# Gated pooling mixer followed by stick-breaking attention and gated residuals

A Trainium2 kernel in Tile, and a series of changes to it. Each change is traced through the code, then its result is given.

The kernel runs 2048 tokens in four chunks of 512. A generator, `stream`, emits the mixer, projection and output matmuls, while the main loop emits the attention slots through `front`, `turn` and `gather` and advances the stream by a set number of steps per half-turn. Weights pass through four `io` slots into nine `wpair` tiles, split into a high and a low float32r half, and PE accumulates three products in PSUM. A small clock, `after` and `pass_time`, places splits and stores later in the program. Tile's dependencies order readers and writers, and `tc.keep_in_program_order` pins chosen instructions to their place on their engine.

## The inputs

The reference program's inputs, by name, type and shape:

~~~text
x: float32 [1, 2048, 1024]
p: float32 [2, 1, 2048, 256]
a_norm: float32 [1, 1024]
a_w_in: float32 [1, 1024, 2048]
a_w_group: float32 [1, 4, 256, 256]
a_scale: float32 [1, 1024]
a_w_out: float32 [1, 1024, 1024]
kv_norm: float32 [1024]
w_kv: float32 [1024, 2048]
k_norm: float32 [64]
b_norm: float32 [1, 1024]
b_w_in: float32 [1, 1024, 2048]
b_q_norm: float32 [1, 64]
b_w_out: float32 [1, 1024, 1024]
ple_w: float32 [2, 256, 1024]
ple_gate_w: float32 [2, 1024, 1024]
~~~

## The kernel

This version passes the check below.

~~~python
import heapq
from collections import deque
from contextlib import ExitStack
import concourse.bass as bass
import concourse.tile as tile
from concourse import mybir
from concourse._compat import with_exitstack
from concourse.masks import make_identity
F32 = mybir.dt.float32
F32R = mybir.dt.float32r
AF = mybir.ActivationFunctionType
ALU = mybir.AluOpType
AX = mybir.AxisListType
P = 128
D = 1024
S = 2048
KT = D // P
NH = 16
HD = 64
W5 = 512
WB = 256
NSUB = S // W5
EPS = 1e-6
WIN = (2, 4, 8, 16)
HALO = 16
UNITS = 9
LAG_T, LAG_G = 3, 4
def f(ap):
    return ap.bitcast(F32)
@with_exitstack
def trunk_kernel(ctx, tc, x, p, a_norm, wu_t, wz_a, w_group, a_scale, a_w_out, kv_norm, w_kv,
                 k_norm, b_norm, b_w_q, b_w_z, b_q_norm, b_w_out, ple_a, ple_b, gate_a, gate_b, out):
    nc = tc.nc
    V, A, G = nc.vector, nc.scalar, nc.gpsimd
    state = {"solo": True, "boot": True, "hold": False, "turn": 0, "lo": 0, "since": 0, "until": 0, "next": 0}
    class T:
        @staticmethod
        def matmul(*a, **k):
            return held_in_order(nc.tensor.matmul(*a, **k))
        @staticmethod
        def transpose(*a, **k):
            return held_in_order(nc.tensor.transpose(*a, **k))
    def held_in_order(ins):
        return tc.keep_in_program_order(ins) if state["hold"] else ins
    waiting = []
    time = {"now": 0, "seq": 0}
    def after(n, do):
        heapq.heappush(waiting, (time["now"] + n, time["seq"], do))
        time["seq"] += 1
    def store(n, **k):
        after(n, lambda: nc.sync.dma_start(**k))
    def late(n, *todo):
        def do():
            for op in todo:
                tc.keep_in_program_order(op())
        after(n, do)
    def pass_time(n=1):
        time["now"] += n
        while waiting and waiting[0][0] <= time["now"]:
            heapq.heappop(waiting)[2]()
    def timed(gen):
        for _ in gen:
            pass_time()
            yield
    cp = ctx.enter_context(tc.tile_pool(name="cp", bufs=1))
    dram = ctx.enter_context(tc.tile_pool(name="dram", bufs=1, space=bass.MemoryType.DRAM))
    ident = cp.tile([P, P], F32, name="ident")
    make_identity(nc, ident)
    ones = cp.tile([P, 1], F32, name="ones")
    V.memset(ones, 1.0)
    floor = cp.tile([P, W5], F32, name="floor")
    V.memset(floor, 0.0)
    G.affine_select(out=floor[:, W5 - P :], in_=floor[:, W5 - P :], pattern=[[-1, P]], compare_op=ALU.is_gt,
                    fill=1.0, base=0, channel_multiplier=1)
    neghalf = cp.tile([P, 8], F32, name="neghalf")
    V.memset(neghalf, -0.5)
    rcnt = cp.tile([P, 4, HALO], F32, name="rcnt")
    for g, w in enumerate(WIN):
        V.memset(rcnt[:, g, :], 1.0 / w)
        for i in range(w - 1):
            V.memset(rcnt[:, g, i : i + 1], 1.0 / (i + 1))
    g_a = cp.tile([P, KT], F32, name="g_a")
    gains = cp.tile([P, 3 * KT], F32, name="gains")
    g_s, g_b, g_kv = (gains[:, i * KT : (i + 1) * KT] for i in range(3))
    gqk = cp.tile([P, 1], F32, name="gqk")
    gs = cp.tile([P, 2], F32, name="gs")
    halo = [[cp.tile([P, HALO], F32, name=f"halo{o}_{i}") for i in range(2)] for o in range(KT)]
    for o in range(KT):
        V.memset(halo[o][0], 0.0)
    def scratch(name, shape):
        return dram.tile(shape, F32, name=name)
    x2d = [[scratch(f"x2d{s}_{o}", [P, W5]) for o in range(KT)] for s in range(NSUB)]
    zd = [[scratch(f"zd{s}_{o}", [P, W5]) for o in range(KT)] for s in range(NSUB)]
    od = [[scratch(f"od{s}_{o}", [P, 2, W5]) for o in range(KT)] for s in range(NSUB)]
    qd = [[scratch(f"qd{s}_{h}", [2, HD, W5]) for h in range(NH)] for s in range(NSUB)]
    kd = [[scratch(f"kd{s}_{h}", [2, HD, W5]) for h in range(NH)] for s in range(NSUB)]
    vd = [[scratch(f"vd{s}_{b}", [8, P, 4, P]) for b in range(2)] for s in range(NSUB)]
    vraw = [scratch(f"vraw{b}", [S, W5]) for b in range(2)]
    pool = ctx.enter_context(tc.tile_pool(name="pool", bufs=2))
    psum = ctx.enter_context(tc.tile_pool(name="psum", bufs=2, space=bass.MemoryType.PSUM))
    def flat(tag, bufs, dt=F32):
        return lambda nm, dt=dt: pool.tile([P, W5], dt, tag=tag, name=nm, bufs=bufs)
    io = flat("io", 4)
    tmp_ = lambda nm: pool.tile([P, HALO + W5], F32, tag="tmp", name=nm, bufs=6)
    tmp = lambda nm: tmp_(nm)[:, 0:W5]
    row = flat("row", 6)
    keyt = flat("kk", 2, F32R)
    valt = flat("vv", 2, F32R)
    qryt = flat("q", 4, F32R)
    ppt = flat("pp", 8)
    pair = lambda nm: pool.tile([P, 2, W5], F32R, tag="act", name=nm, bufs=16)
    t4 = lambda nm: pool.tile([P, 2, W5], F32R, tag="t4", name=nm, bufs=4)
    att = lambda nm: pool.tile([P, 2, W5], F32R, tag="at", name=nm, bufs=3)
    def bank(tag, nm):
        return psum.tile([P, W5], F32, tag=tag, name=nm)
    def dense():
        if not state["solo"]:
            return bank("psd", "psd")
        state["turn"] += 1
        return bank(("psd", "psl", "pso")[state["turn"] % 3], "psd")
    def turned():
        return bank("psa", "pst").rearrange("q (j t) -> q j t", j=4)
    def rsqrt_mean(out_ap, ss, n, tag):
        w = ss.shape[-1]
        ms = pool.tile([P, w], F32, tag=tag + "ms", name="ms")
        G.tensor_scalar(out=ms, in0=ss, scalar1=1.0 / n, scalar2=EPS, op0=ALU.mult, op1=ALU.add)
        G.tensor_tensor(out=out_ap, in0=ms, in1=neghalf[:, 0:w], op=ALU.pow)
    def booted(ins):
        if state["boot"]:
            tc.keep_in_program_order(ins)
    def split(pr, src, lo, n=0):
        high = lambda: A.copy(out=pr[:, 0], in_=src)
        low = lambda: lo.tensor_tensor(out=pr[:, 1], in0=src, in1=f(pr[:, 0]), op=ALU.subtract)
        if n and not state["solo"]:
            late(n, high, low)
        else:
            high()
            low()
    once = {}
    plan = []
    later = []
    wq = {"out": 0, "back": 0, "cap": 1}
    held = deque()
    def put_split(pr, raw, kts, gain):
        if gain is None:
            A.copy(out=pr[:, 0], in_=raw)
            state["lo"] += 1
            (G if state["lo"] % 3 and not state["boot"] else V).tensor_tensor(out=pr[:, 1], in0=raw, in1=f(pr[:, 0]), op=ALU.subtract)
            return
        for i, kt in enumerate(kts):
            g = gain[:, kt : kt + 1]
            booted(A.activation(out=pr[:, 0, i], in_=raw[:, i], func=AF.Identity, scale=g))
            booted(V.scalar_tensor_tensor(out=pr[:, 1, i], in0=raw[:, i], scalar=g, in1=f(pr[:, 0, i]),
                                          op0=ALU.mult, op1=ALU.subtract))
    def unit(key, src, kts, n, gain, keep):
        kk = len(kts)
        pr = pool.tile([P, 2, kk, n], F32R, tag="wpair", name="wpair", bufs=UNITS)
        if key in once:
            nc.sync.dma_start(out=f(pr), in_=once[key])
            return pr, kts
        raw = io("wraw").rearrange("q (k n) -> q k n", k=kk)
        booted(nc.sync.dma_start(out=raw, in_=src[:, kts[0] : kts[-1] + 1]))
        def finish():
            put_split(pr, raw, kts, gain)
            if keep:
                store(70, out=once[key], in_=f(pr))
        if keep:
            once[key] = scratch(f"once{len(once)}", [P, 2, kk, n])
        if state["boot"]:
            later.append(finish)
        else:
            finish()
        return pr, kts
    def pump():
        while wq["out"] < len(plan) and wq["out"] - wq["back"] < wq["cap"]:
            key, src, kts, n, gain, keep = plan[wq["out"]]
            if src is None and (key not in once or wq["out"] < first_chunk):
                return
            held.append(unit(key, src, kts, n, gain, keep))
            wq["out"] += 1
    def take(n):
        pump()
        return [held.popleft() for _ in range(n)]
    def give_back():
        wq["back"] += 1
        pump()
    PAIRS = [(0, 1), (2, 3), (4, 5), (6, 7)]
    def plan_block(nm, src, b, gain=None, keep=False, order=PAIRS):
        for kts in order:
            plan.append(((nm, b, kts), None if src is None else src[b], kts, WB, gain, keep))
    def plan_wide(nm, src, b, gain, keep):
        for kt in range(KT):
            plan.append(((nm, b, kt), src[b], (kt,), W5, gain, keep))
    def plan_kvq(s, b):
        keep = s >= b
        plan_wide("q", b_w_q, b, g_b, keep)
        plan_wide("k", w_kv, b, g_kv, keep)
        plan_wide("v", w_kv, 2 + b, g_kv, keep)
    def plan_group(g):
        plan.append((("wg", g), w_group[g], (0, 1), WB, None, False))
    def plan_post():
        for b in range(4):
            plan_block("bo", b_w_out, b)
        for b in range(4):
            plan_block("bg", gate_b, b)
            plan_block("bl", ple_b, b, order=PAIRS[:1])
    for s in range(NSUB):
        for g in (3, 2, 1, 0):
            if s == 0:
                plan_group(g)
            plan_block("za", wz_a, g, g_a, True)
            plan_block("wf", None, g)
        for b in range(4):
            plan_block("ao", a_w_out, b, keep=True, order=PAIRS[::-1])
        for b in range(4):
            plan_block("ag", gate_a, b, keep=True)
            plan_block("al", ple_a, b, keep=True, order=PAIRS[:1])
        if s:
            plan_kvq(s, 0)
        for b in range(4):
            plan_block("zb", b_w_z, b, g_b, True)
        if not s:
            plan_kvq(s, 0)
        plan_kvq(s, 1)
        if s == 0:
            first_chunk = len(plan)
    for c in range(NSUB):
        plan_post()
    def product(ps, us, acts, c0, back):
        n = len(acts)
        i = 0
        for u, kts in us:
            for e, kt in enumerate(kts):
                hi, lo = (u[:, l, e, c0 : c0 + P] for l in range(2))
                T.matmul(ps, hi, acts[kt][:, 0], start=(i == 0), stop=False)
                yield
                T.matmul(ps, hi, acts[kt][:, 1], start=False, stop=False)
                yield
                i += 1
                T.matmul(ps, lo, acts[kt][:, 0], start=False, stop=(i == n))
                if back and e == len(kts) - 1:
                    give_back()
                yield
    def product2(pss, us, acts):
        n = sum(len(kts) for _, kts in us)
        i = [0, 0]
        for part, back in ((us[:-1], False), (us[-1:], True)):
            for k in range(2):
                for u, kts in part:
                    for e, kt in enumerate(kts):
                        hi, lo = (u[:, l, e, k * P : k * P + P] for l in range(2))
                        T.matmul(pss[k], hi, acts[kt][:, 0], start=(i[k] == 0), stop=False)
                        yield
                        T.matmul(pss[k], hi, acts[kt][:, 1], start=False, stop=False)
                        yield
                        i[k] += 1
                        T.matmul(pss[k], lo, acts[kt][:, 0], start=False, stop=(i[k] == n))
                        yield
        for _ in us:
            give_back()
    maps = {}
    def fold_load(g):
        raws = {}
        for h in range(2):
            for c in range(2):
                raws[c, h] = io("uraw")
                nc.sync.dma_start(out=raws[c, h], in_=wu_t[2 * g + c, :, h * W5 : (h + 1) * W5])
        fold_split(g, raws)
    def fold_split(g, raws):
        parts = maps[g] = {}
        for h in range(2):
            for c in range(2):
                hi, lo = ppt("uh", F32R), ppt("ul", F32R)
                booted(A.copy(out=hi, in_=raws[c, h]))
                booted(V.tensor_tensor(out=lo, in0=raws[c, h], in1=f(hi), op=ALU.subtract))
                parts[c, h] = (hi, lo)
    def fold(g):
        parts = maps.pop(g)
        (wg, _), = take(1)
        for kts in PAIRS:
            ps = dense().rearrange("q (e n) -> q e n", e=2)
            for e, kt in enumerate(kts):
                ks = slice(kt % 4 * P, kt % 4 * P + P)
                for c in range(2):
                    for l, r in ((0, 0), (1, 0), (0, 1)):
                        T.matmul(ps[:, e], parts[c, kt // 4][l][:, ks], wg[:, r, c],
                                 start=(c == 0 and l == r), stop=(c == 1 and r == 1))
                        yield
            pr = pool.tile([P, 2, 2, WB], F32R, tag="wpair", name="wpair", bufs=UNITS)
            for e, kt in enumerate(kts):
                gn = g_a[:, kt : kt + 1]
                booted(A.activation(out=pr[:, 0, e], in_=ps[:, e], func=AF.Identity, scale=gn))
                booted(V.scalar_tensor_tensor(out=pr[:, 1, e], in0=ps[:, e], scalar=gn, in1=f(pr[:, 0, e]),
                                              op0=ALU.mult, op1=ALU.subtract))
            assert plan[wq["out"]][0] == ("wf", g, kts) and wq["out"] - wq["back"] < UNITS
            held.append((pr, kts))
            wq["out"] += 1
            d = once["wf", g, kts] = scratch(f"wf{g}_{kts[0]}", [P, 2, 2, WB])
            store(60, out=d, in_=f(pr))
        give_back()
    def bcast(r, nm):
        ps = turned()
        for j in range(4):
            T.transpose(ps[:, j, :], r[:, j : j + 1].to_broadcast([P, P]), ident)
        rb = pool.tile([P, W5], F32, tag="rb", name="rb" + nm, bufs=2)
        A.copy(out=rb, in_=ps.rearrange("q j t -> q (j t)"))
        return rb
    def token_norm(total, nm):
        ps = turned()
        for j in range(4):
            T.matmul(ps[:, 0, j : j + 1], total[:, j * P : (j + 1) * P], ones, start=True, stop=True)
        return rooted(ps, nm)
    def rooted(ps, nm):
        ss = pool.tile([P, 4], F32, tag="ss" + nm, name="ss")
        A.copy(out=ss, in_=ps[:, 0, 0:4])
        r = pool.tile([P, 4], F32, tag="r" + nm, name="r")
        rsqrt_mean(r, ss, D, nm)
        return r
    def gather_squares(ck, nm, o, src):
        if o == 0:
            ck[nm] = pool.tile([P, W5], F32, tag="acc", name="acc", bufs=1)
            A.activation(out=ck[nm], in_=src, func=AF.Square)
            return
        sq = tmp("sq")
        A.activation(out=sq, in_=src, func=AF.Square)
        G.tensor_tensor(out=ck[nm], in0=ck[nm], in1=sq, op=ALU.add)
    chunk = [{} for _ in range(NSUB)]
    first_x, first_u = [], {}
    def load_first():
        two = [t4("u0") for _ in range(2)]
        for h in range(2):
            for c in range(2):
                first_u[c, h] = f(two[h])[:, c]
                ins = (nc.scalar if c else nc.sync).dma_start(out=first_u[c, h],
                                                             in_=wu_t[6 + c, :, h * W5 : (h + 1) * W5])
                if not c:
                    booted(ins)
            if h == 0:
                pump()
        nc.scalar.dma_start(out=g_a, in_=a_norm)
        for o in range(KT):
            xin = (qryt, ppt, keyt, valt)[(0, 2, 0, 3, 0, 2, 0, 3)[o]]("xin", F32)
            ins = (nc.scalar if o == 1 else nc.sync).dma_start(out=xin, in_=x[o * P : (o + 1) * P, 0:W5])
            if o != 1:
                booted(ins)
            first_x.append(xin)
            if o in (3, 5, 7):
                wq["cap"] += 1
                pump()
        wq["cap"] = UNITS
        pump()
    def cast_first(os):
        for o in os:
            pr = pair("xp")
            booted(A.copy(out=pr[:, 0], in_=first_x[o]))
            booted(V.tensor_tensor(out=pr[:, 1], in0=first_x[o], in1=f(pr[:, 0]), op=ALU.subtract))
            chunk[0].setdefault("x", []).append(pr)
    def square_first(i):
        if i == 0:
            chunk[0]["sums"] = turned()
        sq = tmp("sq")
        booted(A.activation(out=sq, in_=first_x[i], func=AF.Square))
        for j in range(4):
            T.matmul(chunk[0]["sums"][:, 0, j : j + 1], sq[:, j * P : (j + 1) * P], ones,
                     start=(i + j == 0), stop=(i == KT - 1 and j == 3))
    def root_first():
        chunk[0]["r1"] = rooted(chunk[0].pop("sums"), "x")
    def norm_first():
        chunk[0]["rb1"] = bcast(chunk[0].pop("r1"), "x")
    def warm():
        ps = bank("pso", "warm")
        for _ in range(3):
            T.matmul(ps, ident, floor, start=True, stop=True)
    def boot():
        state["hold"] = True
        load_first()
        warm()
        later.pop(0)()
        fold_split(3, first_u)
        run = fold(3)
        def folds(n):
            for _ in range(n):
                next(run, None)
        cast_first(range(4))
        folds(13)
        later.pop(0)()
        cast_first((4, 5))
        later.pop(0)()
        cast_first((6, 7))
        later.pop(0)()
        later.pop(0)()
        folds(36)
        for dst, v in ((g_s, a_scale), (g_b, b_norm), (g_kv, kv_norm), (gs[:, 0:1], k_norm), (gs[:, 1:2], b_q_norm)):
            nc.sync.dma_start(out=dst, in_=v)
        booted(V.scalar_tensor_tensor(out=gqk, in0=gs[:, 1:2], scalar=HD ** -0.5, in1=gs[:, 0:1],
                                      op0=ALU.mult, op1=ALU.mult))
    def prep(s):
        ck = chunk[s]
        ck["x"] = []
        for o in range(KT):
            xin = io("xin")
            nc.sync.dma_start(out=xin, in_=x[o * P : (o + 1) * P, s * W5 : (s + 1) * W5])
            pr = pair("xp")
            split(pr, xin, G)
            ck["x"].append(pr)
            gather_squares(ck, "acc1", o, xin)
            yield
        r = token_norm(ck["acc1"], "x")
        yield
        ck["rb1"] = bcast(r, "x")
        yield
    def silu(ps, rb):
        zr, sg = tmp("zr"), tmp("sg")
        V.tensor_tensor(out=zr, in0=ps, in1=rb, op=ALU.mult)
        A.activation(out=sg, in_=zr, func=AF.Sigmoid)
        G.tensor_tensor(out=zr, in0=zr, in1=sg, op=ALU.mult)
        return zr
    def pooled(s, o, ps, zr):
        ck, g = chunk[s], o // 2
        win = WIN[g]
        ub, us = tmp_("ub"), tmp_("us")
        G.tensor_copy(out=ub[:, 0:HALO], in_=halo[o][s % 2])
        V.tensor_tensor(out=ub[:, HALO:], in0=ps, in1=ck["rb1"], op=ALU.mult)
        G.tensor_copy(out=halo[o][(s + 1) % 2], in_=ub[:, W5 : W5 + HALO])
        cur, lo, sh = ub, 0, 1
        while sh < win:
            lo += sh
            n = HALO + W5 - sh
            V.tensor_tensor(out=us[:, lo:][:, ::-1], in0=cur[:, lo:][:, ::-1], in1=cur[:, lo - sh : n][:, ::-1],
                            op=ALU.add)
            cur, sh = us, sh * 2
        if s == 0:
            t0 = pool.tile([P, HALO], F32, tag="t0", name="t0")
            V.tensor_tensor(out=t0, in0=us[:, HALO : 2 * HALO], in1=rcnt[:, g], op=ALU.mult)
        po = us[:, HALO:]
        V.scalar_tensor_tensor(out=po, in0=po, scalar=1.0 / win, in1=ub[:, HALO:], op0=ALU.mult, op1=ALU.subtract)
        if s == 0:
            V.tensor_tensor(out=po[:, 0:HALO], in0=t0, in1=ub[:, HALO : 2 * HALO], op=ALU.subtract)
        V.scalar_tensor_tensor(out=po, in0=po, scalar=g_s[:, o : o + 1], in1=zr, op0=ALU.mult, op1=ALU.mult)
        pr = pair("mp")
        split(pr, po, G if o > 1 else V, 10)
        ck["m"][o] = pr
    def hooked(gen, hooks):
        for n, _ in enumerate(gen):
            for h in hooks.get(n, ()):
                h()
            yield
    def mixer_first():
        ck = chunk[0]
        ck["m"] = {}
        us = take(4)
        pss = [dense(), dense()]
        yield from product(pss[0], us, ck["x"], 0, 0)
        hooks = {15 + 3 * i: [lambda i=i: square_first(i)] for i in range(3)}
        yield from hooked(product(pss[1], us, ck["x"], P, 1), hooks)
        us = take(4)
        zs = []
        hooks = {3 * i: [lambda i=i: square_first(3 + i)] for i in range(5)}
        hooks[12] += [root_first] + later
        later.clear()
        hooks |= {21: [norm_first], 22: [lambda: zs.extend(silu(ps, ck["rb1"]) for ps in pss)]}
        for k in range(2):
            ps = dense()
            yield from hooked(product(ps, us, ck["x"], k * P, k), {} if k else hooks)
            pooled(0, 6 + k, ps, zs[k])
        state["boot"] = state["hold"] = False
        fold_load(2)
        while later:
            later.pop(0)()
    def mixer(s):
        ck = chunk[s]
        if s == 0:
            yield from mixer_first()
        else:
            ck["m"] = {}
        for g in (3, 2, 1, 0)[s == 0 :]:
            if s == 0:
                yield from fold(g)
            us, zs = take(4), []
            for k in range(2):
                ps = dense()
                yield from product(ps, us, ck["x"], k * P, k)
                zs.append(silu(ps, ck["rb1"]))
            if s == 0 and g:
                fold_load(g - 1)
            us = take(4)
            for k in range(2):
                ps = dense()
                yield from product(ps, us, ck["x"], k * P, k)
                pooled(s, 2 * g + k, ps, zs[k])
    def out_steps(acts, residual):
        res, ahead = [], deque()
        def request(o):
            if o < KT:
                xr = io("xr")
                nc.sync.dma_start(out=xr, in_=residual(o))
                ahead.append(xr)
        request(0)
        request(1)
        for b in range(4):
            us = take(4)
            pss = [dense(), dense()] if b == 0 else []
            if pss:
                yield from product2(pss, us, acts)
            for k in range(2):
                if pss:
                    ps = pss[k]
                else:
                    ps = dense()
                    yield from product(ps, us, acts, k * P, k)
                xr = ahead.popleft()
                request(2 * b + k + 2)
                V.tensor_tensor(out=xr, in0=ps, in1=xr, op=ALU.add)
                pr = pair("x1")
                split(pr, xr, V if k else G, 7)
                res.append(pr)
        return res
    def load_ple(l, c):
        ple = []
        for k in range(2):
            pin = io("pin")
            nc.sync.dma_start(out=pin, in_=p[l, k * P : (k + 1) * P, c * W5 : (c + 1) * W5])
            pr = pair("ple")
            split(pr, pin, V)
            ple.append(pr)
        return ple
    def gate_steps(x1, ple, put, ahead=lambda: None):
        for b in range(4):
            us, ul = take(4), take(1)
            if b == 1:
                ahead()
            pss = [dense(), dense()] if b == 0 else []
            if pss:
                yield from product2(pss, us, x1)
            for k in range(2):
                o = 2 * b + k
                xj = tmp("xj")
                G.tensor_tensor(out=xj, in0=f(x1[o][:, 0]), in1=f(x1[o][:, 1]), op=ALU.add)
                if pss:
                    ps = pss[k]
                else:
                    ps = dense()
                    yield from product(ps, us, x1, k * P, k)
                sg = tmp("sg")
                A.activation(out=sg, in_=ps, func=AF.Sigmoid)
                pl = dense()
                yield from product(pl, ul, ple, k * P, k)
                V.tensor_tensor(out=sg, in0=pl, in1=sg, op=ALU.mult)
                V.tensor_tensor(out=sg, in0=sg, in1=xj, op=ALU.add)
                put(o, sg)
    lag = []
    STEPS = []
    for j in (0, 2):
        STEPS += [(j, kt) for kt in range(4)]
        STEPS += [(j + i, kt + 4 * (1 - i)) for kt in range(4) for i in (1, 0)]
        STEPS += [(j + 1, kt) for kt in range(4, KT)]
    def kvq(s, kind, b):
        ck = chunk[s]
        us = take(KT)
        banks, early = {}, []
        for j, kt in STEPS:
            tk = slice(j * P, (j + 1) * P)
            if kt == 0:
                banks[j] = dense()
            u = us[kt][0]
            for xh, wh in ((0, 0), (1, 0), (0, 1)):
                T.matmul(banks[j], ck["x2"][kt][:, xh, tk], u[:, wh, 0], start=(kt == 0 and xh == wh),
                         stop=(kt == KT - 1 and wh == 1))
                if j == 3 and wh:
                    give_back()
                yield
            calm = state["solo"] or 7 <= state["since"] <= state["until"] - 3
            if lag and calm and time["now"] >= max(state["next"], lag[0][0]):
                lag.pop(0)[1]()
                state["next"] = time["now"] + 9
            if kt < KT - 1:
                continue
            done = [(j, banks.pop(j))]
            if "r2" not in ck:
                qs = row("qs")
                A.copy(out=qs, in_=done[0][1])
                early.append((j, qs))
                if j == 0:
                    continue
                ck["r2"] = token_norm(ck["acc2"], "y")
                done = early
            if kind == "v" and j == 3:
                while lag:
                    lag.pop(0)[1]()
            for i, ps in done:
                rj = ck["r2"][:, i : i + 1]
                (valued if kind == "v" else keyed)(s, kind, b, i, ps, rj)
    def valued(s, kind, b, j, ps, rj):
        vr = row("vr")
        A.activation(out=vr, in_=ps, func=AF.Identity, scale=rj)
        vs = tmp("vs")
        r0 = s * W5 + j * P
        store(6, out=vraw[b][r0 : r0 + P], in_=vr)
        def shifted():
            if r0:
                nc.sync.dma_start(out=vs, in_=vraw[b][r0 - 1 : r0 + P - 1])
                return
            V.memset(vs[0:1], 0.0)
            for lo, hi in ((0, 112), (112, P - 1)):
                nc.sync.dma_start(out=vs[lo + 1 : hi + 1], in_=vraw[b][lo:hi])
        after(16, shifted)
        after(38, lambda: differences(s, b, j, vr, vs))
    def differences(s, b, j, vr, vs):
        G.tensor_tensor(out=vs, in0=vs, in1=vr, op=ALU.subtract)
        vs = vs.rearrange("q (h d) -> q h d", d=HD)
        vv = t4("vv").rearrange("q l (h d) -> q (l h d)", d=HD).rearrange("q (h l d) -> q h l d", l=2, d=HD)
        late(10, lambda: A.copy(out=vv[:, :, 0, :], in_=vs),
             lambda: V.tensor_tensor(out=vv[:, :, 1, :], in0=vs, in1=f(vv[:, :, 0, :]), op=ALU.subtract))
        store(22, out=vd[s][b][:, :, j, :].rearrange("h q n -> q h n"),
              in_=f(vv).rearrange("q h e d -> q h (e d)"))
    def keyed(s, kind, b, j, ps, rj):
        qs = row("qs")
        q8 = qs.rearrange("q (h d) -> q h d", d=HD)
        A.activation(out=qs, in_=ps, func=AF.Identity, scale=rj)
        sq = tmp("sqq")
        A.activation(out=sq, in_=qs, func=AF.Square)
        ss = pool.tile([P, 8], F32, tag="ssq", name="ssq")
        rq = pool.tile([P, 8], F32, tag="rq", name="rq")
        V.tensor_reduce(out=ss, in_=sq.rearrange("q (h d) -> q h d", d=HD), op=ALU.add, axis=AX.X)
        rsqrt_mean(rq, ss, HD, "q")
        V.tensor_tensor(out=q8, in0=q8, in1=rq.unsqueeze(2).to_broadcast([P, 8, HD]), op=ALU.mult)
        rows = chunk[s].setdefault((kind, b), [])
        rows.append(qs)
        if j < 3:
            return
        def finish(m):
            pt = turned()
            for i in range(4):
                T.transpose(pt[:, i, :], rows[i][:, m * P : (m + 1) * P], ident)
            pt = pt.rearrange("q j t -> q (j t)")
            hl = t4("hl")
            A.activation(out=f(hl[:, 1]), in_=pt, func=AF.Identity, scale=1.0 if kind == "k" else gqk)
            A.copy(out=hl[:, 0], in_=f(hl[:, 1]))
            G.tensor_tensor(out=hl[:, 1], in0=f(hl[:, 1]), in1=f(hl[:, 0]), op=ALU.subtract)
            for e in range(2):
                store(18, out=(kd if kind == "k" else qd)[s][8 * b + 2 * m + e].rearrange("l d n -> d l n"),
                      in_=f(hl)[e * HD : (e + 1) * HD])
        for m in range(4):
            lag.append((time["now"] + 34, lambda m=m: finish(m)))
    def every(gen, n, side):
        i = 0
        for _ in gen:
            i += 1
            if i % n == 0:
                next(side, None)
            yield
    def put_x2(s):
        ck = chunk[s]
        ck["x2"] = []
        def put(o, t):
            store(12, out=x2d[s][o], in_=t)
            pr = pair("x2")
            split(pr, t, V, 5)
            ck["x2"].append(pr)
            gather_squares(ck, "acc2", o, t)
        return put
    def gate_z(s):
        ck = chunk[s]
        def put(o, zr):
            sg = tmp("sg")
            A.activation(out=sg, in_=zr, func=AF.Sigmoid)
            G.tensor_tensor(out=zr, in0=zr, in1=sg, op=ALU.mult)
            store(20, out=zd[s][o], in_=zr)
        first = []
        if "r2" in ck:
            ck["rb2"] = bcast(ck["r2"], "y")
        else:
            us = take(4)
            pss = [dense(), dense()]
            yield from product2(pss, us, ck["x2"])
            for k in range(2):
                zr = row("zr")
                A.copy(out=zr, in_=pss[k])
                first.append(zr)
            ck["r2"] = token_norm(ck["acc2"], "y")
        for b in range(1 if first else 0, 4):
            us = take(4)
            for k in range(2):
                o = 2 * b + k
                ps = dense()
                for i, _ in enumerate(product(ps, us, ck["x2"], k * P, k)):
                    if first and o == 2 and i == 20:
                        ck["rb2"] = bcast(ck["r2"], "y")
                    if first and o in (2, 3) and i == 21:
                        zr = first[o - 2]
                        V.tensor_tensor(out=zr, in0=zr, in1=ck["rb2"], op=ALU.mult)
                        put(o - 2, zr)
                    yield
                zr = tmp("zr")
                V.tensor_tensor(out=zr, in0=ps, in1=ck["rb2"], op=ALU.mult)
                put(o, zr)
    marks = set()
    def first_part(s):
        ck = chunk[s]
        yield from mixer(s)
        x1 = yield from out_steps(ck["m"], lambda o: x[o * P : (o + 1) * P, s * W5 : (s + 1) * W5])
        ple = load_ple(0, s)
        yield from gate_steps(x1, ple, put_x2(s))
        ck["side"] = prep(s + 1) if s + 1 < NSUB else iter(())
        if not s:
            yield from every(gate_z(s), 48, ck["side"])
        for kind in "qkv":
            yield from every(kvq(s, kind, 0), 48, ck["side"])
        after(60, lambda: marks.add((s, 0)))
        if s:
            yield from every(gate_z(s), 48, ck["side"])
    def second_part(s):
        ck = chunk[s]
        for kind in "qkv":
            if kind == "v" and s + 1 == NSUB:
                load_heads(0, KT)
            yield from every(kvq(s, kind, 1), 96, ck["side"])
        for _ in ck["side"]:
            pass
        after(60, lambda: marks.add((s, 1)))
    heads = {}
    def load_heads(c, n):
        og = heads.setdefault(c, [])
        for h2 in range(len(og), n):
            pr = last.get("pair") if (c, h2) == (NSUB - 1, KT - 1) else None
            if pr is None:
                pr = pair("og")
                nc.sync.dma_start(out=f(pr), in_=od[c][h2])
            og.append(pr)
    def post(c):
        load_heads(c, KT)
        x3 = yield from out_steps(heads[c], lambda o: x2d[c][o])
        ple = load_ple(1, c)
        ahead = (lambda: load_heads(c + 1, 6)) if c + 2 < NSUB else lambda: None
        yield from gate_steps(x3, ple, lambda o, t: store(
            14, out=out[o * P : (o + 1) * P, c * W5 : (c + 1) * W5], in_=t), ahead)
    def stream():
        yield from first_part(0)
        for c in range(NSUB):
            yield from second_part(c)
            if c < NSUB - 1:
                yield from first_part(c + 1)
        for c in range(NSUB - 1):
            yield from post(c)
    kept = []
    def keep(key, src, kts):
        raw = io("kraw").rearrange("q (k n) -> q k n", k=2)
        nc.sync.dma_start(out=raw, in_=src[:, kts[0] : kts[-1] + 1])
        pr = t4("kp").rearrange("q l (k n) -> q l k n", k=2)
        put_split(pr, raw, kts, None)
        d = once[key] = scratch(f"once{len(once)}", [P, 2, 2, WB])
        store(44, out=d, in_=f(pr))
    for b in range(4):
        for kts in PAIRS:
            kept.append((("bo", b, kts), b_w_out[b], kts))
            kept.append((("bg", b, kts), gate_b[b], kts))
        kept.append((("bl", b, PAIRS[0]), ple_b[b], PAIRS[0]))
    def load_q(c, h):
        qa, qb = qryt("qa"), qryt("qb")
        nc.sync.dma_start(out=f(qa), in_=qd[c][h].rearrange("l d n -> (l d) n"))
        left = [0, 1]
        def swap():
            while left:
                l = left.pop()
                tc.keep_in_program_order(A.copy(out=qb[(1 - l) * HD : (2 - l) * HD], in_=qa[l * HD : (l + 1) * HD]))
        return qa, qb, swap
    def load_k(kc, h):
        kk = keyt("kk")
        nc.sync.dma_start(out=f(kk), in_=kd[kc][h].rearrange("l d n -> (l d) n"))
        return kk
    def load_v(kc, h):
        vv = valt("vv").rearrange("q (k n) -> q k n", k=4)
        nc.sync.dma_start(out=f(vv), in_=vd[kc][h // 8][h % 8])
        return vv
    def load_ends(c, b):
        en = pool.tile([P, 4, 4], F32, tag="en", name="en")
        for j in range(4):
            nc.sync.dma_start(out=en[:, :, j], in_=vraw[b][c * W5 + j * P + P - 1].rearrange("(m q) -> q m", q=P))
        return en
    last = {}
    ends = {}
    def front(st, j):
        w = (j + 1) * P if st["diag"] else W5
        r0 = W5 - w
        ps = bank("psl", "psl")
        qs = slice(j * P, (j + 1) * P)
        (qa, qb, swap), kk = st["q"], st["k"]
        swap()
        T.matmul(ps[:, :w], qa[:, qs], kk[:, :w], start=True, stop=False)
        T.matmul(ps[:, :w], qb[:, qs], kk[:, :w], start=False, stop=True)
        pp = ppt("pp")
        A.activation(out=pp[:, r0:], in_=ps[:, :w], func=AF.Sigmoid, scale=-1.0)
        def scan():
            least = floor[:, r0:][:, ::-1] if st["diag"] else floor[:, 0:1].to_broadcast([P, w])
            V.tensor_tensor_scan(out=pp[:, r0:][:, ::-1], data0=pp[:, r0:][:, ::-1], data1=least,
                                 initial=1.0 if st["diag"] else st["carry"][j], op0=ALU.mult, op1=ALU.max)
            st["carry"][j] = pp[:, r0 : r0 + 1]
            st["a"].append((pp, r0))
        return scan
    def turn(st, kt):
        j0 = kt if st["diag"] else 0
        pt = bank("psa", "psa")
        for j in range(j0, 4):
            pp, r0 = st["a"][j]
            T.transpose(pt[:, j * P : (j + 1) * P], pp[:, r0 + kt * P : r0 + (kt + 1) * P], ident)
        at = att("at")
        cs = slice(j0 * P, W5)
        A.copy(out=at[:, 0, cs], in_=pt[:, cs])
        st["at"][kt] = at
        return lambda: V.tensor_tensor(out=at[:, 1, cs], in0=pt[:, cs], in1=f(at[:, 0, cs]), op=ALU.subtract)
    def gather(st, kt):
        cs = slice((kt if st["diag"] else 0) * P, W5)
        if st["diag"] and kt == 0:
            st["o"].append(bank("pso", "pso"))
        if st["last"] and kt == 1 and st["h"] % 2:
            st["zt"] = io("zt")
            nc.sync.dma_start(out=st["zt"], in_=zd[st["c"]][st["h"] // 2])
        po, at, vv = st["o"][0], st["at"].pop(kt), st["v"]
        T.matmul(po[:, cs], vv[:, kt, :], at[:, 0, cs], start=(st["diag"] and kt == 0), stop=False)
        T.matmul(po[:, cs], vv[:, kt, :], at[:, 1, cs], start=False, stop=(st["last"] and kt == 3))
        if st["last"] and kt == 3:
            half, os, c, h2 = st["h"] % 2, st["os"], st["c"], st["h"] // 2
            mine, other = slice(half * HD, (half + 1) * HD), slice((1 - half) * HD, (2 - half) * HD)
            A.copy(out=os[mine], in_=po[other])
            V.tensor_tensor(out=os[mine], in0=po[mine], in1=os[mine], op=ALU.add)
            if half:
                gated(c, h2, os, st["zt"])
    def gated(c, h2, os, zt):
        for j in range(4):
            js = slice(j * P, (j + 1) * P)
            A.activation(out=os[:, js], in_=os[:, js], func=AF.Identity, bias=ends[c, h2 // 4][:, h2 % 4, j : j + 1])
        G.tensor_tensor(out=os, in0=os, in1=zt, op=ALU.mult)
        pr = t4("op")
        split(pr, os, G)
        if (c, h2) == (NSUB - 1, KT - 1):
            last["pair"] = pr
        else:
            store(20, out=od[c][h2], in_=f(pr))
    slots = [(c, h, kc) for c in range(NSUB) for h in range(NH) for kc in range(c, -1, -1)]
    active, head = {}, {}
    run = timed(stream())
    def until(mark):
        while mark not in marks:
            next(run)
    queries = {}
    def begin(i):
        c, h, kc = slots[i]
        until((c, h // 8))
        if kc == c:
            if h % 8 == 0:
                ends[c, h // 8] = load_ends(c, h // 8)
            os = head["os"] if h % 2 else pool.tile([P, W5], F32, tag="os", name="os", bufs=2)
            head.clear()
            head.update(q=queries.pop((c, h), None) or load_q(c, h), carry=[None] * 4, o=[], os=os)
        active[i] = dict(head, c=c, h=h, k=load_k(kc, h), diag=kc == c, last=kc == 0, a=[], at={})
    def begin_v(i):
        c, h, kc = slots[i]
        active[i]["v"] = load_v(kc, h)
    def rate(i):
        c = slots[min(i, len(slots) - 1)][0]
        parts = 66 + (0, 0, -8, -5.5)[c]
        return (parts * 24.0) / (64 * (c + 1) - (5 if c < NSUB - 1 else 0))
    boot()
    until((0, 0))
    state["solo"], state["hold"] = False, True
    begin(0)
    for _ in range(44):
        next(run)
    owed = 0.0
    count = 0
    def fill(share):
        nonlocal owed, count
        owed += share
        state["since"], state["until"] = 0, int(owed)
        while owed >= 1.0:
            state["since"] += 1
            next(run, None)
            owed -= 1.0
            count += 1
            if count % 54 == 0 and kept and (1, 1) in marks:
                keep(*kept.pop(0))
    for n in range(2 * len(slots) + LAG_G + 1):
        i, j = divmod(n, 2)
        i2, j2 = divmod(n - LAG_T, 2)
        i3, j3 = divmod(n - LAG_G, 2)
        both = lambda h: (2 * h, 2 * h + 1)
        if 0 <= i3 < len(slots):
            for kt in both(j3):
                gather(active[i3], kt)
            if j3:
                active.pop(i3)
        lows = [turn(active[i2], kt) for kt in both(j2)] if 0 <= i2 < len(slots) else []
        scans = []
        if i < len(slots):
            if j == 0 and i + 1 < len(slots):
                begin(i + 1)
            elif j == 0:
                load_heads(NSUB - 1, 6)
            scans = [front(active[i], jj) for jj in both(j)]
            st = active[i]
            if st["diag"] and j == 0 and st["h"] % 8 < 7 and st["c"]:
                queries[st["c"], st["h"] + 1] = load_q(st["c"], st["h"] + 1)
            if j and i + 1 < len(slots):
                active[i + 1]["q"][2]()
        if j2 == 1 and -1 <= i2 < len(slots) - 1:
            begin_v(i2 + 1)
        for do in lows + scans:
            do()
        fill(2 * rate(i))
    for _ in run:
        pass
    pass_time(100)
    load_heads(NSUB - 1, KT)
    state["solo"], state["hold"] = True, False
    for _ in timed(post(NSUB - 1)):
        pass
    pass_time(100)
    assert not kept and wq["out"] == len(plan)
_OUTS = [((1024, 2048), 'float32')]
def _laid_out(inputs):
    import numpy as np
    def blocks(w, n):
        k, cols = w.shape
        return w.reshape(k // 128, 128, cols // n, n).transpose(2, 1, 0, 3)
    def column(v):
        return v.reshape(-1, 128).T
    a = {k: np.asarray(v) for k, v in inputs.items()}
    a_in, b_in = a["a_w_in"][0], a["b_w_in"][0]
    group = a["a_w_group"][0]
    return {
        "x": a["x"][0].T,
        "p": a["p"][:, 0].transpose(0, 2, 1),
        "a_norm": column(a["a_norm"][0]),
        "wu_t": a_in[:, :1024].T.reshape(8, 128, 1024),
        "wz_a": blocks(a_in[:, 1024:], 256),
        "a_w_group": np.concatenate([blocks(g, 256) for g in group]),
        "a_scale": column(a["a_scale"][0]),
        "a_w_out": blocks(a["a_w_out"][0], 256),
        "kv_norm": column(a["kv_norm"]),
        "w_kv": blocks(a["w_kv"], 512),
        "k_norm": column(np.tile(a["k_norm"], 2)),
        "b_norm": column(a["b_norm"][0]),
        "b_w_q": blocks(b_in[:, :1024], 512),
        "b_w_z": blocks(b_in[:, 1024:], 256),
        "b_q_norm": column(np.tile(a["b_q_norm"][0], 2)),
        "b_w_out": blocks(a["b_w_out"][0], 256),
        "ple_a": blocks(a["ple_w"][0], 256),
        "ple_b": blocks(a["ple_w"][1], 256),
        "gate_a": blocks(a["ple_gate_w"][0], 256),
        "gate_b": blocks(a["ple_gate_w"][1], 256),
    }
def kernel(**inputs):
    import numpy as _np
    import concourse.bacc as _bacc
    import concourse.tile as _tile
    from concourse import mybir as _mybir
    from concourse.bass_utils import run_bass_kernel_spmd as _run
    nc = _bacc.Bacc("TRN2", target_bir_lowering=False, num_devices=1)
    arrays, args = {}, []
    for name, a in _laid_out(inputs).items():
        a = _np.ascontiguousarray(a)
        arrays[f"in_{name}_dram"] = a
        args.append(nc.dram_tensor(f"in_{name}_dram", a.shape, _mybir.dt.from_np(a.dtype), kind="ExternalInput").ap())
    for i, (shape, dtype) in enumerate(_OUTS):
        dt = _mybir.dt.from_np(_np.dtype(dtype))
        args.append(nc.dram_tensor(f"out_{i}_dram", shape, dt, kind="ExternalOutput").ap())
    with _tile.TileContext(nc, schedule_with_timeline_sim=True) as tc:
        trunk_kernel(tc, *args)
    r = _run(nc, [arrays], core_ids=[0])
    got = tuple(r.results[0][f"out_{i}_dram"] for i in range(len(_OUTS)))
    return _np.ascontiguousarray(got[0].T)[None]
~~~

## The check

Each version is built for the chip and then run in the instruction-level simulator with its race detector on. The run must end, and the outputs must be finite and agree with the reference within bounds. A version can fail by a data race (a PSUM bank conflict among them), a semaphore race, a deadlock, NaN or inf, wrong values, a read of memory that it has not written, or a refusal by the build. The simulator fills memory that was never written with NaN and refuses most reads of bytes that still belong to an earlier tile. Tile gives a tile its slot at its first write; tiles of one tag take their slots in the order in which the code first writes them, while other ready work may be reordered; a deadlock over slots is found when the kernel is built.

## Change 1, to the kernel above

~~~diff
--- before.py
+++ after.py
@@ -100,7 +100,13 @@
     psum = ctx.enter_context(tc.tile_pool(name="psum", bufs=2, space=bass.MemoryType.PSUM))
     def flat(tag, bufs, dt=F32):
         return lambda nm, dt=dt: pool.tile([P, W5], dt, tag=tag, name=nm, bufs=bufs)
-    io = flat("io", 4)
+    io_ = flat("io", 4)
+    ring = deque([None] * 4, maxlen=4)
+    def io(nm, owner=None):
+        if ring[0] is not None:
+            settle(ring[0])
+        ring.append(owner)
+        return io_(nm)
     tmp_ = lambda nm: pool.tile([P, HALO + W5], F32, tag="tmp", name=nm, bufs=6)
     tmp = lambda nm: tmp_(nm)[:, 0:W5]
     row = flat("row", 6)
@@ -141,15 +147,16 @@
     later = []
     wq = {"out": 0, "back": 0, "cap": 1}
     held = deque()
+    held_split = tc.keep_in_program_order
     def put_split(pr, raw, kts, gain):
         if gain is None:
-            A.copy(out=pr[:, 0], in_=raw)
+            held_split(A.copy(out=pr[:, 0], in_=raw))
             state["lo"] += 1
             (G if state["lo"] % 3 and not state["boot"] else V).tensor_tensor(out=pr[:, 1], in0=raw, in1=f(pr[:, 0]), op=ALU.subtract)
             return
         for i, kt in enumerate(kts):
             g = gain[:, kt : kt + 1]
-            booted(A.activation(out=pr[:, 0, i], in_=raw[:, i], func=AF.Identity, scale=g))
+            held_split(A.activation(out=pr[:, 0, i], in_=raw[:, i], func=AF.Identity, scale=g))
             booted(V.scalar_tensor_tensor(out=pr[:, 1, i], in0=raw[:, i], scalar=g, in1=f(pr[:, 0, i]),
                                           op0=ALU.mult, op1=ALU.subtract))
     def unit(key, src, kts, n, gain, keep):
@@ -158,7 +165,7 @@
         if key in once:
             nc.sync.dma_start(out=f(pr), in_=once[key])
             return pr, kts
-        raw = io("wraw").rearrange("q (k n) -> q k n", k=kk)
+        raw = io("wraw", pr).rearrange("q (k n) -> q k n", k=kk)
         booted(nc.sync.dma_start(out=raw, in_=src[:, kts[0] : kts[-1] + 1]))
         def finish():
             put_split(pr, raw, kts, gain)
@@ -169,8 +176,14 @@
         if state["boot"]:
             later.append(finish)
         else:
+            unsplit[id(pr)] = finish
+            after(14, lambda: settle(pr))
+        return pr, kts
+    unsplit = {}
+    def settle(pr):
+        finish = unsplit.pop(id(pr), None)
+        if finish:
             finish()
-        return pr, kts
     def pump():
         while wq["out"] < len(plan) and wq["out"] - wq["back"] < wq["cap"]:
             key, src, kts, n, gain, keep = plan[wq["out"]]
@@ -230,6 +243,7 @@
         n = len(acts)
         i = 0
         for u, kts in us:
+            settle(u)
             for e, kt in enumerate(kts):
                 hi, lo = (u[:, l, e, c0 : c0 + P] for l in range(2))
                 T.matmul(ps, hi, acts[kt][:, 0], start=(i == 0), stop=False)
@@ -247,6 +261,7 @@
         for part, back in ((us[:-1], False), (us[-1:], True)):
             for k in range(2):
                 for u, kts in part:
+                    settle(u)
                     for e, kt in enumerate(kts):
                         hi, lo = (u[:, l, e, k * P : k * P + P] for l in range(2))
                         T.matmul(pss[k], hi, acts[kt][:, 0], start=(i[k] == 0), stop=False)
@@ -409,11 +424,16 @@
         yield
         ck["rb1"] = bcast(r, "x")
         yield
+    def gated_late(zr, sg):
+        n = 0 if state["solo"] else 5
+        late(n, lambda: A.activation(out=sg, in_=zr, func=AF.Sigmoid))
+        after(n, lambda: G.tensor_tensor(out=zr, in0=zr, in1=sg, op=ALU.mult))
+        if not n:
+            pass_time(0)
     def silu(ps, rb):
         zr, sg = tmp("zr"), tmp("sg")
         V.tensor_tensor(out=zr, in0=ps, in1=rb, op=ALU.mult)
-        A.activation(out=sg, in_=zr, func=AF.Sigmoid)
-        G.tensor_tensor(out=zr, in0=zr, in1=sg, op=ALU.mult)
+        gated_late(zr, sg)
         return zr
     def pooled(s, o, ps, zr):
         ck, g = chunk[s], o // 2
@@ -563,6 +583,7 @@
             if kt == 0:
                 banks[j] = dense()
             u = us[kt][0]
+            settle(u)
             for xh, wh in ((0, 0), (1, 0), (0, 1)):
                 T.matmul(banks[j], ck["x2"][kt][:, xh, tk], u[:, wh, 0], start=(kt == 0 and xh == wh),
                          stop=(kt == KT - 1 and wh == 1))
@@ -583,6 +604,8 @@
                 if j == 0:
                     continue
                 ck["r2"] = token_norm(ck["acc2"], "y")
+                if s:
+                    lag.append((time["now"] + 20, lambda: ck.update(rb2=bcast(ck["r2"], "y"))))
                 done = early
             if kind == "v" and j == 3:
                 while lag:
@@ -609,9 +632,9 @@
         G.tensor_tensor(out=vs, in0=vs, in1=vr, op=ALU.subtract)
         vs = vs.rearrange("q (h d) -> q h d", d=HD)
         vv = t4("vv").rearrange("q l (h d) -> q (l h d)", d=HD).rearrange("q (h l d) -> q h l d", l=2, d=HD)
-        late(10, lambda: A.copy(out=vv[:, :, 0, :], in_=vs),
+        late(12, lambda: A.copy(out=vv[:, :, 0, :], in_=vs),
              lambda: V.tensor_tensor(out=vv[:, :, 1, :], in0=vs, in1=f(vv[:, :, 0, :]), op=ALU.subtract))
-        store(22, out=vd[s][b][:, :, j, :].rearrange("h q n -> q h n"),
+        store(24, out=vd[s][b][:, :, j, :].rearrange("h q n -> q h n"),
               in_=f(vv).rearrange("q h e d -> q h (e d)"))
     def keyed(s, kind, b, j, ps, rj):
         qs = row("qs")
@@ -663,13 +686,10 @@
         ck = chunk[s]
         def put(o, zr):
             sg = tmp("sg")
-            A.activation(out=sg, in_=zr, func=AF.Sigmoid)
-            G.tensor_tensor(out=zr, in0=zr, in1=sg, op=ALU.mult)
-            store(20, out=zd[s][o], in_=zr)
+            gated_late(zr, sg)
+            store(24, out=zd[s][o], in_=zr)
         first = []
-        if "r2" in ck:
-            ck["rb2"] = bcast(ck["r2"], "y")
-        else:
+        if "r2" not in ck:
             us = take(4)
             pss = [dense(), dense()]
             yield from product2(pss, us, ck["x2"])
@@ -864,8 +884,10 @@
     until((0, 0))
     state["solo"], state["hold"] = False, True
     begin(0)
-    for _ in range(44):
+    for i in range(44):
         next(run)
+        if i == 24:
+            active[0]["q"][2]()
     owed = 0.0
     count = 0
     def fill(share):
~~~

This change defers weight splits to `settle`, registers each `wraw` with its owner in the `io` `ring`, delays the gating sigmoid through `gated_late`, queues `rb2` on `lag`, and shifts the `vv` and `zd` stores. Two things are to be checked: whether every reader of a `wpair` tile, `fold` included, follows its `finish`, and whether each `wraw` is split before its `io` slot is needed again.

`product`, `product2` and `kvq` call `settle(u)` before their first matmul on `u`, and a tile found in `once` is written by the DMA in `unit`. `fold` has no such call. The `wg` units of groups 3 and 2 are loaded during boot, so their `finish` sits in `later`: one runs before `fold(3)`, the other in `hooks[12]`, before `fold(2)`. Those of groups 1 and 0 are loaded by the `give_back()` that closes the preceding `fold`. Two products on `za` and two on `wf`, 96 steps, follow before the next `fold`, and `after(14, ...)` fires first. Every reader follows its `finish`.

`ring` has four entries and `io` four slots. Each `io` call first settles the owner of the tile four calls back. At the end of `kvq(0, "q", 0)`, loads come at steps 87, 90, 93 and 96, and `xin` also at 96. That call emits the split of step 87 before `xin`'s DMA, so on ACT the kept split precedes the copy of `xin`. It frees a slot without needing `xin`.

Verdict: it passes the check.

Result: the version passed the check.

## Change 2, on top of change 1

~~~diff
--- before.py
+++ after.py
@@ -177,7 +177,7 @@
             later.append(finish)
         else:
             unsplit[id(pr)] = finish
-            after(14, lambda: settle(pr))
+            after(5, lambda: settle(pr))
         return pr, kts
     unsplit = {}
     def settle(pr):
@@ -574,11 +574,12 @@
         STEPS += [(j, kt) for kt in range(4)]
         STEPS += [(j + i, kt + 4 * (1 - i)) for kt in range(4) for i in (1, 0)]
         STEPS += [(j + 1, kt) for kt in range(4, KT)]
+    FIRST_STEPS = [(j, kt) for kt in range(KT) for j in range(2)] + STEPS[16:]
     def kvq(s, kind, b):
         ck = chunk[s]
         us = take(KT)
         banks, early = {}, []
-        for j, kt in STEPS:
+        for j, kt in STEPS if "r2" in ck else FIRST_STEPS:
             tk = slice(j * P, (j + 1) * P)
             if kt == 0:
                 banks[j] = dense()
@@ -632,8 +633,8 @@
         G.tensor_tensor(out=vs, in0=vs, in1=vr, op=ALU.subtract)
         vs = vs.rearrange("q (h d) -> q h d", d=HD)
         vv = t4("vv").rearrange("q l (h d) -> q (l h d)", d=HD).rearrange("q (h l d) -> q h l d", l=2, d=HD)
-        late(12, lambda: A.copy(out=vv[:, :, 0, :], in_=vs),
-             lambda: V.tensor_tensor(out=vv[:, :, 1, :], in0=vs, in1=f(vv[:, :, 0, :]), op=ALU.subtract))
+        after(6, lambda: G.tensor_copy(out=vv[:, :, 0, :], in_=vs))
+        after(6, lambda: G.tensor_tensor(out=vv[:, :, 1, :], in0=vs, in1=f(vv[:, :, 0, :]), op=ALU.subtract))
         store(24, out=vd[s][b][:, :, j, :].rearrange("h q n -> q h n"),
               in_=f(vv).rearrange("q h e d -> q h (e d)"))
     def keyed(s, kind, b, j, ps, rj):
@@ -818,6 +819,9 @@
             st["a"].append((pp, r0))
         return scan
     def turn(st, kt):
+        if st["last"] and kt == 0 and st["h"] % 2:
+            st["zt"] = io("zt")
+            nc.sync.dma_start(out=st["zt"], in_=zd[st["c"]][st["h"] // 2])
         j0 = kt if st["diag"] else 0
         pt = bank("psa", "psa")
         for j in range(j0, 4):
@@ -832,9 +836,6 @@
         cs = slice((kt if st["diag"] else 0) * P, W5)
         if st["diag"] and kt == 0:
             st["o"].append(bank("pso", "pso"))
-        if st["last"] and kt == 1 and st["h"] % 2:
-            st["zt"] = io("zt")
-            nc.sync.dma_start(out=st["zt"], in_=zd[st["c"]][st["h"] // 2])
         po, at, vv = st["o"][0], st["at"].pop(kt), st["v"]
         T.matmul(po[:, cs], vv[:, kt, :], at[:, 0, cs], start=(st["diag"] and kt == 0), stop=False)
         T.matmul(po[:, cs], vv[:, kt, :], at[:, 1, cs], start=False, stop=(st["last"] and kt == 3))
@@ -851,11 +852,11 @@
             A.activation(out=os[:, js], in_=os[:, js], func=AF.Identity, bias=ends[c, h2 // 4][:, h2 % 4, j : j + 1])
         G.tensor_tensor(out=os, in0=os, in1=zt, op=ALU.mult)
         pr = t4("op")
-        split(pr, os, G)
+        split(pr, os, G, 12)
         if (c, h2) == (NSUB - 1, KT - 1):
             last["pair"] = pr
         else:
-            store(20, out=od[c][h2], in_=f(pr))
+            store(34, out=od[c][h2], in_=f(pr))
     slots = [(c, h, kc) for c in range(NSUB) for h in range(NH) for kc in range(c, -1, -1)]
     active, head = {}, {}
     run = timed(stream())
~~~

This change settles weights after 5 steps, adds `FIRST_STEPS` to `kvq`, moves the `vv` split to `G`, loads `zt` in `turn`, and delays the `op` split and store. Two things are to be checked: whether `zt` can hold an `io` slot from `turn` to `gated` without blocking a needed weight load, and whether `op` and `vv` are written before their stores within four `t4` slots.

`turn(st, 0)` of slot `i` runs at half-turn `2 * i + 3` and `gated` at `2 * i + 5`, so one `zt` spans two half-turns. Odd heads' last slots are at least four half-turns apart, so only one lives at a time. Beside it, units are loaded raw for `kvq(0, ..., 1)` and `kvq(1, ..., 1)`; later units are in `once`. The `give_back()` calls that load them are at least three steps apart and each split comes after 5, so at most two `wraw` tiles are unsplit. One `zt` and two `wraw` leave a slot of four, and a weight load finds room. `keep` emits the split of each `kraw` at once; those that fall in `out_steps(2)` come after its steps 8, 62, 116 and 170, where two `xr` are unsplit, so with `zt` they make four.

`vv` gets its copy and then its difference on `G` 6 steps after `differences`, and its store comes at 24. `op` gets both writes at 12 and its store at 34; for the last pair, `pass_time(100)` emits the writes before `load_heads` hands it over. In every `t4` tile after boot the writes are emitted together, and, except for the last pair, which no `t4` tile follows, the stores that free it are DMAs needing only them. A full tag therefore delays a writer but cannot close a circle.

Verdict: it passes the check.

Result: the version passed the check.

## Change 3, on top of change 1

~~~diff
--- before.py
+++ after.py
@@ -657,14 +657,17 @@
                 T.transpose(pt[:, i, :], rows[i][:, m * P : (m + 1) * P], ident)
             pt = pt.rearrange("q j t -> q (j t)")
             hl = t4("hl")
-            A.activation(out=f(hl[:, 1]), in_=pt, func=AF.Identity, scale=1.0 if kind == "k" else gqk)
-            A.copy(out=hl[:, 0], in_=f(hl[:, 1]))
-            G.tensor_tensor(out=hl[:, 1], in0=f(hl[:, 1]), in1=f(hl[:, 0]), op=ALU.subtract)
+            if kind == "k":
+                split(hl, pt, V)
+            else:
+                A.activation(out=hl[:, 0], in_=pt, func=AF.Identity, scale=gqk)
+                V.scalar_tensor_tensor(out=hl[:, 1], in0=pt, scalar=gqk, in1=f(hl[:, 0]),
+                                       op0=ALU.mult, op1=ALU.subtract)
             for e in range(2):
                 store(18, out=(kd if kind == "k" else qd)[s][8 * b + 2 * m + e].rearrange("l d n -> d l n"),
                       in_=f(hl)[e * HD : (e + 1) * HD])
         for m in range(4):
-            lag.append((time["now"] + 34, lambda m=m: finish(m)))
+            lag.append((time["now"] + 28, lambda m=m: finish(m)))
     def every(gen, n, side):
         i = 0
         for _ in gen:
@@ -678,7 +681,7 @@
         def put(o, t):
             store(12, out=x2d[s][o], in_=t)
             pr = pair("x2")
-            split(pr, t, V, 5)
+            split(pr, t, V)
             ck["x2"].append(pr)
             gather_squares(ck, "acc2", o, t)
         return put
@@ -686,10 +689,13 @@
         ck = chunk[s]
         def put(o, zr):
             sg = tmp("sg")
-            gated_late(zr, sg)
-            store(24, out=zd[s][o], in_=zr)
+            A.activation(out=sg, in_=zr, func=AF.Sigmoid)
+            G.tensor_tensor(out=zr, in0=zr, in1=sg, op=ALU.mult)
+            store(20, out=zd[s][o], in_=zr)
         first = []
-        if "r2" not in ck:
+        if "r2" in ck:
+            ck["rb2"] = bcast(ck["r2"], "y")
+        else:
             us = take(4)
             pss = [dense(), dense()]
             yield from product2(pss, us, ck["x2"])
~~~

This change splits `hl` straight from `pt` in `finish`, shortens its lag to 28, makes the `put_x2` split and `gate_z` gating immediate, and restores the `rb2` broadcast in `gate_z`. Two things are to be checked: whether the `rb2` from `lag`, the one from `gate_z` and `rb1` share two `rb` slots safely, and whether `pt` keeps its `psa` bank until `V` has read it.

For `s` of 1 or more, `rb1` is last read in `mixer(s)`, before any `kvq`. The `lag` entry is emitted before `gate_z`, since the "v" pass empties `lag` at `j == 3`. `gate_z` rebinds `ck["rb2"]` first, so that tile has no reader and its slot is free after its `A.copy`. The new `rb2` takes one of the two slots, since `rb1` is done too. The next chunk's `rb1` comes on the tenth advance of `prep`: six in `kvq`, four in the 192 steps of `gate_z`. Two `rb` tiles are then in use, for two slots. Chunk 0 queues no `lag` entry and makes one `rb2`.

`pt` is read first by ACT into `hl[:, 0]`, then by `V` for `hl[:, 1]`, which needs that result, so `V` is the last reader and Tile holds the bank until it is done. `V` waits for the ACT write, which also needs a `t4` slot that an earlier tile's store frees, and for four transposes already ahead on PE; later transposes wait for the bank, and nothing `V` needs lies behind them. The Trainium skill's PSUM page allows a VectorE instruction one tensor input from PSUM, and `pt` is the only one.

Verdict: it passes the check.

Result: the version passed the check.

## Change 4, to the kernel above

~~~diff
--- before.py
+++ after.py
@@ -620,8 +620,8 @@
         sq = tmp("sqq")
         A.activation(out=sq, in_=qs, func=AF.Square)
         ss = pool.tile([P, 8], F32, tag="ssq", name="ssq")
+        V.tensor_reduce(out=ss, in_=sq.rearrange("q (h d) -> q h d", d=HD), op=ALU.add, axis=AX.X)
         rq = pool.tile([P, 8], F32, tag="rq", name="rq")
-        V.tensor_reduce(out=ss, in_=sq.rearrange("q (h d) -> q h d", d=HD), op=ALU.add, axis=AX.X)
         rsqrt_mean(rq, ss, HD, "q")
         V.tensor_tensor(out=q8, in0=q8, in1=rq.unsqueeze(2).to_broadcast([P, 8, HD]), op=ALU.mult)
         rows = chunk[s].setdefault((kind, b), [])
@@ -634,9 +634,12 @@
                 T.transpose(pt[:, i, :], rows[i][:, m * P : (m + 1) * P], ident)
             pt = pt.rearrange("q j t -> q (j t)")
             hl = t4("hl")
-            A.activation(out=f(hl[:, 1]), in_=pt, func=AF.Identity, scale=1.0 if kind == "k" else gqk)
-            A.copy(out=hl[:, 0], in_=f(hl[:, 1]))
-            G.tensor_tensor(out=hl[:, 1], in0=f(hl[:, 1]), in1=f(hl[:, 0]), op=ALU.subtract)
+            if kind == "k":
+                split(hl, pt, V)
+            else:
+                A.activation(out=hl[:, 0], in_=pt, func=AF.Identity, scale=gqk)
+                V.scalar_tensor_tensor(out=hl[:, 1], in0=pt, scalar=gqk, in1=f(hl[:, 0]),
+                                       op0=ALU.mult, op1=ALU.subtract)
             for e in range(2):
                 store(18, out=(kd if kind == "k" else qd)[s][8 * b + 2 * m + e].rearrange("l d n -> d l n"),
                       in_=f(hl)[e * HD : (e + 1) * HD])
~~~

This change moves the `rq` allocation after the `tensor_reduce` and makes `finish` derive both halves of `hl` directly from `pt`, with the low half on `V`. Two things are to be checked: whether `hl[:, 0]` plus `hl[:, 1]` equals `pt`, scaled by `gqk` for queries, and whether `pt` keeps its `psa` bank until `V` has read it without blocking the transposes held in order.

For keys, `split(hl, pt, V)` copies `pt` into the float32r half `hl[:, 0]` and then writes `pt` minus that half into `hl[:, 1]`, so the sum is `pt` up to the rounding of the low half. For queries, ACT writes `pt` scaled by `gqk`, and `V.scalar_tensor_tensor` computes `pt` times `gqk` minus the same `hl[:, 0]`, so the sum is the scaled `pt`. Each `V` instruction has `pt` as its only PSUM tensor, within the limit of one that the Trainium skill's PSUM page gives; `gqk` is a pointer scalar. `rq` gets its slot at its first write in `rsqrt_mean`, which follows the `tensor_reduce` in either order.

`pt` fills one of two `psa` banks with four transposes. Its readers are ACT and then `V`, which also needs `hl[:, 0]`; Tile frees the bank after `V`. Transposes held in order on PE that want this bank wait for that read. The read depends on the four transposes ahead of them and on one ACT instruction that itself needs those, for queries `gqk` from boot, and a `t4` slot, which an earlier tile's store DMA frees. Nothing points forward on PE, so the bank is released.

Verdict: it passes the check.

Result: the version passed the check.
